# A change to a kernel

A Trainium2 kernel in Tile for eight cores. Each change is traced through the code before it is run; then its result is given, and at the end why.

## The inputs

From the reference program:

~~~python
D_MODEL = 1024
BATCH = 1
SEQ = 512
DEPTH = 1
HEAD_DIM = 64
N_HEADS_A = 8
N_HEADS_B = 8
DIL_PATTERNS = ((128, 1), (512, 4), (2048, 16))
BAND_BLOCK = 128
ROT_DIM = HEAD_DIM // 4
ROPE_THETA = 500000.0
NSA_GROUPS = 2
NSA_HPG = N_HEADS_B // NSA_GROUPS
CMP_LEN = 32
CMP_STRIDE = 16
CMP_HIDDEN = 4 * HEAD_DIM
SLC_BLOCK = 64
SLC_TOPK = 16
WIN = 512
Q_CHUNK = 128
D_FF = 2816
CONV_W = 3
ALPHA = (2 * DEPTH) ** 0.25
BETA = (8 * DEPTH) ** -0.25
LN_EPS = 1e-5
NEG = -1e30
MIX_WIDTH = (N_HEADS_A + N_HEADS_B) * HEAD_DIM
IN_SPLITS = (N_HEADS_A * HEAD_DIM,) * 3 + (N_HEADS_B * HEAD_DIM,) + (NSA_GROUPS * HEAD_DIM,) * 6 + (N_HEADS_B * 3,)
IN_WIDTH = sum(IN_SPLITS)
kernel_name = 'hybrid_dilated_nsa_convffn'
_first_inputs = setup_float32
_narrow_inputs = setup_float32
~~~

The reference program's inputs, by name, type and shape, before any split over the cores:

~~~text
x: bfloat16 [1, 512, 1024]
c: bfloat16 [1, 1024]
w_ada: bfloat16 [1, 1024, 6144]
b_ada: bfloat16 [1, 6144]
w_in: bfloat16 [1, 1024, 2840]
pe_cmp: bfloat16 [1, 32, 64]
w_ck1: bfloat16 [1, 2048, 256]
w_ck2: bfloat16 [1, 256, 64]
w_cv1: bfloat16 [1, 2048, 256]
w_cv2: bfloat16 [1, 256, 64]
w_o: bfloat16 [1, 1024, 1024]
ln1_g: bfloat16 [1, 1024]
ln1_b: bfloat16 [1, 1024]
w_up: bfloat16 [1, 1024, 5632]
conv_w: bfloat16 [1, 3, 2816]
conv_b: bfloat16 [1, 2816]
w_down: bfloat16 [1, 2816, 1024]
ln2_g: bfloat16 [1, 1024]
ln2_b: bfloat16 [1, 1024]
~~~

## The kernel

This version passes the check below.

~~~python
import contextlib
import ml_dtypes
import numpy as np
from concourse import mybir
import concourse.bass as bass
AF = mybir.ActivationFunctionType
OP = mybir.AluOpType
AX = mybir.AxisListType
BF = mybir.dt.bfloat16
F32 = mybir.dt.float32
G8 = [list(range(8))]
ALL = ("core_a", "core_b", "hbm")
NEG = -1e30
ALPHA = 2.0 ** 0.25
EPS = 1e-5
IA = 0.625
NB = 128 * 16
NF = 132
def input_shard_spec():
    return {
        "x": (None, ALL, None),
        "conv_w": (None, None, ALL),
        "conv_b": (None, ALL),
    }
def _consts():
    q = np.arange(128)[:, None]
    k = np.arange(128)[None, :]
    am = []
    for off in (0, 1, 2):
        dist = q - k + 128 * off
        ok = dist >= 0
        cnt = (ok & (dist <= 128)).astype(int) + (ok & (dist % 4 == 0)) + (ok & (dist % 16 == 0))
        am.append(np.choose(cnt, [NEG, 0.0, 8.875, 14.0625]))
    caus = np.where(q >= k, 0.0, NEG)
    cmpm = np.full((128, 4, 32), NEG)
    for t in range(4):
        cmpm[:, t, :31] = np.where(np.arange(31)[None] * 16 + 31 <= q + 128 * t, 0.0, NEG)
    eye = np.eye(128)
    mats = [eye, -eye, IA * eye, am[2], am[2], am[1], am[0], am[1].T, am[2].T, am[2].T, caus, caus.T, cmpm.reshape(128, 128)]
    mats.insert(7, am[0].T)
    cb = np.concatenate(mats, 1).astype(np.float32).astype(ml_dtypes.bfloat16)
    P2 = np.where((q % 64) == (k % 64), 0.5, 0.0).astype(np.float32)
    cb = np.concatenate([P2.view(ml_dtypes.bfloat16), cb], 1)
    inv = 1.0 / (500000.0 ** (np.arange(0, 16, 2, dtype=np.float32) / 16))
    pos = np.arange(4)[None, :, None] * 128 + np.arange(128)[:, None, None]
    ang = pos.astype(np.float32) * inv.astype(np.float32)
    cos, sin = np.cos(ang), np.sin(ang)
    cos2 = np.concatenate([cos, cos], -1).reshape(128, 64)
    sinS = np.concatenate([-sin, sin], -1).reshape(128, 64)
    valid = ((np.arange(4)[None] * 128 + np.arange(128)[:, None]) >= 31).astype(np.float32)
    cf = np.concatenate([cos2, sinS, valid], 1).astype(np.float32)
    return cb, cf
def kernel(tc, ins, outs):
    nc = tc.nc
    V, S, P, T, SP = nc.vector, nc.scalar, nc.gpsimd, nc.tensor, nc.sync
    cb_np, cf_np = _consts()
    cb_d = nc.inline_tensor(cb_np, name="kc_bf")
    cf_d = nc.inline_tensor(cf_np, name="kc_f32")
    out = outs[0][0]
    sync_dep = mybir.DependencyInfo(mybir.DependencyClass.Sync, mybir.DependencyReason.DATA)
    ET = mybir.EngineType
    with contextlib.ExitStack() as es:
        pool = es.enter_context(tc.sbuf_pool(name="sb", bufs=1))
        wk = es.enter_context(tc.sbuf_pool(name="wk", bufs=2))
        d16 = es.enter_context(tc.sbuf_pool(name="d16", bufs=3))
        b8 = es.enter_context(tc.sbuf_pool(name="b8", bufs=2))
        pp = es.enter_context(tc.psum_pool(name="ps", bufs=7))
        ppd = es.enter_context(tc.psum_pool(name="psd", bufs=1))
        def ps(shape, dt=F32):
            return pp.tile(shape, dt, name="ps", tag="ps")
        def big8(nm):
            return b8.tile([128, 8, 512], BF, name=nm, tag="big8")
        def load(eng, dst, src, after=None):
            d = eng.dma_start(out=dst, in_=src)
            if after is not None:
                tc.add_manual_dep(d.ins, after.ins.name, sync_dep, reason="bulk load behind an exchange")
            return d
        es.enter_context(tc.manual_schedule(engines={ET.PE, ET.DVE, ET.Activation, ET.SP}))
        small = ppd.tile([128, 512], F32, name="small")
        pdum = small[:, 0:384]
        psm = small[:, 400:416]
        ppe = small[:, 416:424].bitcast(BF)
        pr3 = small[:, 424:432].bitcast(BF)
        def warm(src, n):
            while n > 0:
                cols = min(n, 384)
                T.matmul(pdum[:, 0:cols], src[:, 0:128], src[:, 0:cols], start=True, stop=True)
                n -= cols
        def gather(dst_src, nm, pat, kind="repeat"):
            with tc.collective(replica_groups=G8, shared_outs=[d for d, _ in dst_src], sems=len(dst_src), stream=nm) as cc:
                incs = [cc.remote_dma_broadcast_einops(d, s, remote_sem=cc.sems[i], **{kind: pat})
                        for i, (d, s) in enumerate(dst_src)]
                for i, (d, s) in enumerate(dst_src):
                    cc.wait_inc(cc.sems[i], incs[i], acquire=[d])
        wjunk = pool.tile([128, 512], BF, name="wjunk")
        V.memset(wjunk[:], 0.03)
        epst = pool.tile([128, 2], F32, name="epst")
        V.memset(epst[:, 0:1], 0.0)
        V.memset(epst[:, 1:2], EPS)
        onesb = pool.tile([128, 128], BF, name="onesb")
        V.memset(onesb[:], 1.0)
        qk = {}
        for nm in ("qA", "kA", "qL", "kL", "qW", "kW"):
            qk[nm] = pool.tile([128, 512], BF, name=nm)
            P.memset(qk[nm][64:128], 0.0)
            if nm[0] == "k":
                P.memset(qk[nm][64:65], 1.0)
        xs = pool.tile([128, 512], BF, name="xs")
        xv = ins["x"][0].rearrange("r (h c) -> h r c", h=2)
        SP.dma_start(out=xs[0:64], in_=xv[0])
        SP.dma_start(out=xs[64:128], in_=xv[1])
        rows = pool.tile([14, 128], BF, name="rows")
        S.dma_start(out=rows[0:8], in_=ins["c"][0].rearrange("(k p) -> k p", p=128))
        pid = SP.partition_id()
        cb = pool.tile([128, NB], BF, name="cb")
        cf = pool.tile([128, NF], F32, name="cf")
        S.dma_start(out=cb[:, 0:384], in_=cb_d[:, 0:384])
        S.preload_act_table_set("natural_log_exp_and_others")
        wad = ins["w_ada"][0].rearrange("(k p) n -> p k n", p=128)
        wa1 = pool.tile([128, 8, 256], BF, name="wa1")
        SP.dma_start(out=wa1[:], in_=wad[:, :, bass.ds(pid * 256, 256)])
        wi = ins["w_in"][0].rearrange("(k p) n -> p k n", p=128)
        wins = d16.tile([128, 2, 8, 355], BF, name="wins", tag="d16")
        win, wsc = wins[:, 0], wins[:, 1]
        b2 = ins["b_ada"][0]
        SP.dma_start(out=rows[8:10], in_=b2[bass.ds(pid * 256, 256)].rearrange("(k p) -> k p", p=128))
        SP.dma_start(out=win[:, :, 0:96], in_=wi[:, :, bass.ds(pid * 96 + 2048, 96)])
        for b in range(4):
            SP.dma_start(out=win[:, :, 96 + b * 64 : 160 + b * 64], in_=wi[:, :, bass.ds(pid * 64 + b * 512, 64)])
        P2 = cb[:, 0:256].bitcast(F32)
        ck = cb[:, 256:]
        ident, negid, identA = ck[:, 0:128], ck[:, 128:256], ck[:, 256:384]
        amN, amT = ck[:, 384:896], ck[:, 896:1408]
        caus, causT = ck[:, 1408:1536], ck[:, 1536:1664]
        cmpm = ck[:, 1664:1792].rearrange("p (t n) -> p t n", t=4)
        cos2 = cf[:, 0:64].rearrange("p (t d) -> p t d", t=4)
        sinS = cf[:, 64:128].rearrange("p (t d) -> p t d", t=4)
        valid = cf[:, 128:132]
        def ln_stats(z, nm, between=None, st=None):
            mv = pool.tile([128, 2], F32, name=nm + "mv")
            pm = ps([128, 4])
            if st is None:
                st = pool.tile([128, 6], F32, name=nm + "st")
                V.bn_stats(st[:], z)
            T.matmul(pm[:, 0:2], P2, epst[:], start=True, stop=False)
            V.bn_aggr(mv[:], st[:])
            V.scalar_tensor_tensor(mv[:, 1:2], mv[:, 0:1], mv[:, 0:1], mv[:, 1:2], op0=OP.mult, op1=OP.add)
            T.matmul(pm[:, 0:2], P2, mv[:], start=False, stop=True)
            if between is not None:
                between()
            r = pool.tile([128, 4], F32, name=nm + "r")
            V.tensor_scalar(r[:, 2:3], pm[:, 0:1], pm[:, 0:1], pm[:, 1:2], op0=OP.mult, op1=OP.subtract)
            V.tensor_copy(r[:, 0:1], pm[:, 0:1])
            S.activation(r[:, 3:4], r[:, 2:3], AF.Ln, scale=-1.0)
            S.activation(r[:, 3:4], r[:, 3:4], AF.Exp, scale=-0.5)
            return r[:, 0:1], r[:, 3:4]
        def residual(z, ys, g, ax, st):
            cs_ = [slice(c * 256, c * 256 + 256) for c in range(2)]
            for op, c in ((0, 0), (1, 0), (0, 1), (2, 0), (1, 1), (2, 1)):
                zc = z[:, cs_[c]]
                if op == 0:
                    V.tensor_tensor(zc, ys[c][:, 0:256], g[:, cs_[c]], op=OP.mult)
                elif op == 1:
                    V.tensor_tensor(zc, zc, ax[:, cs_[c]], op=OP.add)
                else:
                    V.bn_stats(st[:, c], zc)
        def transposed(src, nm, scale=None):
            pt = [[ps([128, 128], BF) for _ in range(2)] for _ in range(2)]
            for h in range(2):
                for c in range(4):
                    T.transpose(pt[h][c // 2][:, c % 2 * 64 : c % 2 * 64 + 64], src[h * 64 : h * 64 + 64, c * 128 : c * 128 + 128],
                                ident[h * 64 : h * 64 + 64, h * 64 : h * 64 + 64])
            snd = pool.tile([128, 2, 4, 64], BF, name=nm + "snd")
            dst = big8(nm)
            last = []
            for h in range(2):
                for c in range(4):
                    kt = h * 4 + c
                    src_ = pt[h][c // 2][:, c % 2 * 64 : c % 2 * 64 + 64]
                    if scale is None:
                        if c % 2 == 0:
                            last.append((V.tensor_copy if c == 0 else S.copy)(
                                snd[:, h, c : c + 2].rearrange("p a b -> p (a b)"), pt[h][c // 2][:]))
                        continue
                    a, b = scale[0][:, kt : kt + 1], scale[1][:, kt : kt + 1]
                    if c < 2:
                        last.append(V.tensor_scalar(snd[:, h, c], src_, a, b, op0=OP.mult, op1=OP.add))
                    else:
                        last.append(S.activation(snd[:, h, c], src_, AF.Identity, bias=b, scale=a))
            gather([(dst[:, 4 * h : 4 * h + 4].rearrange("p k (r s) -> p k r s", r=8), snd[:, h]) for h in range(2)],
                   nm, "R p k s -> S p k R s")
            return dst, last
        mod = pool.tile([128, 48], F32, name="mod")
        def ada(w, n, boff, toff, nm):
            pm = ps([128, n])
            for i in range(n):
                for k in range(8):
                    T.matmul(pm[:, i : i + 1], w[:, k, i * 128 : i * 128 + 128], cs[:, k : k + 1], start=k == 0, stop=k == 7)
            my = pool.tile([128, n], F32, name=nm)
            V.tensor_tensor(my[:], pm[:], cT[:, boff : boff + n], op=OP.add)
            dst = mod[:, toff : toff + 8 * n]
            gather([(dst.rearrange("p (r n) -> p r n", n=n), my[:])], nm, "R p n -> S p R n")
        warm(wjunk, 4096)
        pr = ps([128, 16], BF)
        T.transpose(pr[:, 0:8], rows[0:8], ident[0:8, 0:8])
        cT = pool.tile([128, 14], F32, name="cT")
        ce = pool.tile([128, 8], F32, name="ce")
        cs = pool.tile([128, 8], BF, name="cs")
        def silu():
            V.tensor_copy(cT[:, 0:8], pr[:, 0:8])
            V.tensor_scalar(ce[:], cT[:, 0:8], -40.0, None, op0=OP.max)
            S.activation(ce[:], ce[:], AF.Exp, scale=-1.0)
            S.activation(ce[:], ce[:], AF.Ln, bias=1.0)
            S.activation(ce[:], ce[:], AF.Exp, scale=-1.0)
            V.tensor_tensor(cs[:], cT[:, 0:8], ce[:], op=OP.mult)
        mu, rs = ln_stats(xs[:], "l0", silu)
        warm(wjunk, 1536)
        xn = pool.tile([128, 512], BF, name="xn")
        V.tensor_scalar(xn[:], xs[:], mu, rs, op0=OP.subtract, op1=OP.mult)
        pr2 = ps([128, 16], BF)
        T.transpose(pr2[:, 0:10], rows[0:10], ident[0:10, 0:10])
        V.tensor_copy(cT[:, 8:10], pr2[:, 8:10])
        ada(wa1, 2, 8, 0, "ada1")
        uT, ev_u = transposed(xn, "uT")
        warm(wjunk, 5632)
        SP.dma_start(out=rows[10:14], in_=b2[bass.ds(pid * 512 + 2048, 512)].rearrange("(k p) -> k p", p=128))
        load(SP, win[:, :, 352:355], wi[:, :, bass.ds(pid * 3 + 2816, 3)], ev_u[-1])
        load(SP, cb[:, 384:], cb_d[:, 384:], ev_u[-1])
        SP.dma_start(out=cf[:], in_=cf_d[:, :])
        pet = pool.tile([16, 128], BF, name="pet")
        SP.dma_start(out=pet[:], in_=ins["pe_cmp"][0].rearrange("(a l) d -> a (l d)", l=2))
        sc1 = pool.tile([128, 8], F32, name="sc1")
        V.tensor_scalar(sc1[:], mod[:, 8:16], 1.0, None, op0=OP.add)
        sh1 = pool.tile([128, 8], BF, name="sh1")
        V.tensor_copy(sh1[:], mod[:, 0:8])
        brow = pool.tile([128, 355], BF, name="brow")
        P.memset(brow[:], 0.0)
        def fold_scale(lo, hi):
            for k in range(8):
                V.tensor_scalar(wsc[:, k, lo:hi], win[:, k, lo:hi], sc1[:, k : k + 1], None, op0=OP.mult)
        def fold_bias(lo, hi):
            pb = ps([1, 512])
            for k in range(8):
                T.matmul(pb[:, lo:hi], sh1[:, k : k + 1], win[:, k, lo:hi], start=k == 0, stop=k == 7)
            V.tensor_copy(brow[0:1, lo:hi], pb[:, lo:hi])
        def project(lo, hi, outs_, per):
            for h in range(2):
                for t in range(4):
                    for k in range(4 * h, 4 * h + 4):
                        T.matmul(outs_[t], uT[:, k, t * 128 : t * 128 + 128], wsc[:, k, lo:hi],
                                 start=k == 0 and t % per == 0, stop=False)
            for t in range(4):
                T.matmul(outs_[t], onesb[:], brow[:, lo:hi], start=False, stop=t % per == per - 1)
        nat = pool.tile([128, 4, 352], BF, name="nat")
        kvall = pool.tile([128, 4, 768], BF, name="kvall")
        fold_scale(0, 96)
        fold_bias(0, 96)
        fold_scale(96, 352)
        fold_bias(96, 352)
        pj = [ps([128, 2, 96]) for _ in range(2)]
        project(0, 96, [pj[t // 2][:, t % 2] for t in range(4)], 2)
        S.copy(nat[:, 0:2, 256:352], pj[0][:])
        ev_kv = S.copy(nat[:, 2:4, 256:352], pj[1][:])
        warm(wjunk, 1024)
        V.tensor_tensor(wsc[:, :, 352:355], win[:, :, 352:355], sc1[:].unsqueeze(2).to_broadcast([128, 8, 3]), op=OP.mult)
        for k in range(8):
            T.matmul(psm[0:1, 0:3], sh1[:, k : k + 1], win[:, k, 352:355], start=k == 0, stop=k == 7)
        V.tensor_copy(brow[0:1, 352:355], psm[0:1, 0:3])
        gather([(kvall[:].rearrange("p t (r f) -> p t r f", r=8), nat[:, :, 256:352])], "kv", "R p t f -> S p t R f")
        wcs = d16.tile([128, 2, 16, 256], BF, name="wcs", tag="d16")
        wc = {"ck": wcs[:, 0], "cv": wcs[:, 1]}
        for n1 in ("ck", "cv"):
            src = ins["w_%s1" % n1][0].rearrange("(k p) n -> p k n", p=128)
            for i in range(2):
                load(SP, wc[n1][:, 8 * i : 8 * i + 8], src[:, 8 * i : 8 * i + 8], ev_kv)
            wc[n1 + "2"] = pool.tile([128, 2, 64], BF, name="w2" + n1)
            load(SP, wc[n1 + "2"][:], ins["w_%s2" % n1][0].rearrange("(k p) n -> p k n", p=128), ev_kv)
        wa2 = big8("wa2")
        for i in range(2):
            load(SP, wa2[:, :, i * 256 : i * 256 + 256], wad[:, :, bass.ds(pid * 512 + 2048 + i * 256, 256)], ev_kv)
        wo = pool.tile([128, 8, 1024], BF, name="wo")
        for i in range(2):
            for hh in range(2):
                load(SP, wo[hh * 64 : hh * 64 + 64, 4 * i : 4 * i + 4],
                     ins["w_o"][0][hh * 512 + i * 256 : hh * 512 + i * 256 + 256].rearrange("(k p) n -> p k n", p=64), ev_kv)
        crow = pool.tile([4, 384], BF, name="crow")
        SP.dma_start(out=crow[0:3, 0:352], in_=ins["conv_w"][0])
        SP.dma_start(out=crow[3:4, 0:352], in_=ins["conv_b"][0:1])
        wup = pool.tile([128, 8, 704], BF, name="wup")
        wu = ins["w_up"][0].rearrange("(k p) n -> p k n", p=128)
        for at, off, n in ((0, 0, 352), (352, 2816 + 320, 32), (384, 2816, 320)):
            for kk in range(2):
                load(SP, wup[:, 4 * kk : 4 * kk + 4, at : at + n],
                     wu[:, 4 * kk : 4 * kk + 4, bass.ds(pid * 352 + off, n)], ev_kv)
        lnv = pool.tile([128, 4, 512], BF, name="lnv")
        for i, n1 in enumerate(("ln1_g", "ln1_b", "ln2_g", "ln2_b")):
            for hh in range(2):
                load(SP, lnv[hh * 64 : hh * 64 + 64, i], ins[n1][0:1, hh * 512 : hh * 512 + 512].partition_broadcast(64), ev_kv)
        wdn = [d16.tile([128, 8, 1024], BF, name="wdn%d" % t, tag="d16") for t in range(3)]
        wd = ins["w_down"][0].rearrange("(r f) n -> f r n", r=8)
        def load_down(pieces, after):
            for t, i in pieces:
                fs = 128 if t < 2 else 96
                load(SP, wdn[t][:fs, 2 * i : 2 * i + 2], wd[t * 128 : t * 128 + fs, 2 * i : 2 * i + 2], after)
        def rope(eng, tv, n, nm, t0=0):
            nt = tv.shape[1]
            a = pool.tile([128, nt, n, 16], F32, name=nm + "a")
            b = pool.tile([128, nt, n, 16], F32, name=nm + "b")
            cc_ = cos2[:, t0 : t0 + nt].unsqueeze(2).to_broadcast([128, nt, n, 16])
            ss_ = sinS[:, t0 : t0 + nt].unsqueeze(2).to_broadcast([128, nt, n, 16])
            eng.tensor_tensor(a[:], tv, cc_, op=OP.mult)
            eng.tensor_tensor(b[:, :, :, 0:8], tv[:, :, :, 8:16], ss_[:, :, :, 0:8], op=OP.mult)
            eng.tensor_tensor(b[:, :, :, 8:16], tv[:, :, :, 0:8], ss_[:, :, :, 8:16], op=OP.mult)
            eng.tensor_tensor(tv, a[:], b[:], op=OP.add)
        nat4 = nat[:, :, 0:256].rearrange("p t (b d) -> p t b d", d=64)
        def vaug(eng, src, nm):
            v = pool.tile([128, 4, 65], BF, name=nm)
            P.memset(v[:, :, 64:65], 1.0)
            eng.tensor_copy(v[:, :, 0:64], src)
            return v
        def tpose2(a, b=None):
            pt = ps([128, 2, 512], BF)
            for n, srcs in enumerate((a, b)):
                for t in range(4 if srcs is not None else 0):
                    T.transpose(pt[0:64, n, t * 128 : t * 128 + 128], srcs(t), ident)
            return pt[:, 0], pt[:, 1]
        class Head:
            def __init__(self, q, k, v, mask, maskT, nm):
                self.q, self.k, self.v, self.mask, self.maskT = q, k, v, mask, maskT
                self.mx = pool.tile([128, 4], BF, name=nm + "mx")
                self.pT = pool.tile([128, 4, 512], BF, name=nm + "pT")
            def maxima(self, i):
                n = (i + 1) * 128
                s1 = ps([128, 512])
                T.matmul(s1[:, 0:n], self.q[:, i * 128 : i * 128 + 128], self.k[:, 0:n], start=True, stop=False)
                self.mask(s1, i)
                V.reduce_max(self.mx[:, i : i + 1], s1[:, 0:n], axis=AX.X)
            def shift(self):
                m1 = ps([128, 4, 128])
                for i in range(4):
                    T.matmul(m1[64:65, i], self.mx[:, i : i + 1], negid, start=True, stop=True)
                S.copy(self.q[64:65], m1[64:65].rearrange("p a b -> p (a b)"))
            def weights(self, j):
                n = 512 - j * 128
                s2 = ps([128, 512])
                T.matmul(s2[:, 0:n], self.k[:, j * 128 : j * 128 + 128], self.q[:, j * 128 :], start=True, stop=False)
                self.maskT(s2, j)
                S.activation(self.pT[:, j, 0:n], s2[:, 0:n], AF.Exp, scale=0.125)
            def values(self):
                o = ps([128, 4, 65])
                for i in range(4):
                    for j in range(i + 1):
                        T.matmul(o[:, i], self.pT[:, j, (i - j) * 128 : (i - j) * 128 + 128], self.v[:, j], start=j == 0, stop=j == i)
                return o
        def a_mask(s, i):
            T.matmul(s[:, 0 : (i + 1) * 128], identA, amN[:, (3 - i) * 128 :], start=False, stop=True)
        def a_maskT(s, j):
            T.matmul(s[:, 0 : 512 - j * 128], identA, amT[:, 0 : 512 - j * 128], start=False, stop=True)
        def c_mask(s, i):
            T.matmul(s[:, i * 128 : i * 128 + 128], ident, caus, start=False, stop=True)
        def c_maskT(s, j):
            T.matmul(s[:, 0:128], ident, causT, start=False, stop=True)
        vsel = V.partition_id() // 4
        kvb = kvall[:].rearrange("p t (b x) -> p t b x", b=6)
        kvo = pool.tile([128, 4, 4, 64], BF, name="kvo")
        comb = pool.tile([128, 4, 128], BF, name="comb")
        pj = [ps([128, 2, 256]) for _ in range(2)]
        pj = [ps([128, 259]) for _ in range(4)]
        for t in range(4):
            for k in range(8):
                T.matmul(pj[t][:], uT[:, k, t * 128 : t * 128 + 128], wsc[:, k, 96:355], start=k == 0, stop=False)
            T.matmul(pj[t][:], onesb[:], brow[:, 96:355], start=False, stop=True)
            if t < 2:
                S.copy(nat[:, t, 0:256], pj[t][:, 0:256])
        rope(P, nat4[:, 0:2, 0:2, 0:16], 2, "rq0", 0)
        rope(P, nat4[:, 0:2, 3:4, 0:16], 1, "rb0", 0)
        T.transpose(ppe[:], pet[:], ident[0:16, 0:16])
        T.transpose(pr3[:, 0:14], rows[:], ident[0:14, 0:14])
        for j, b in enumerate((0, 2, 4, 1)):
            V.tensor_copy(kvo[:, :, j], kvb[:, :, b, bass.ds(vsel * 64, 64)])
        rope(V, kvo[:, :, 0:3, 0:16], 3, "rk")
        V.tensor_copy(nat[:, 2, 0:256], pj[2][:, 0:256])
        vs_ = vaug(V, kvb[:, :, 3, bass.ds(vsel * 64, 64)], "vs")
        vw_ = vaug(V, kvb[:, :, 5, bass.ds(vsel * 64, 64)], "vw")
        S.copy(nat[:, 3, 0:256], pj[3][:, 0:256])
        gate = pool.tile([128, 4, 3], F32, name="gate")
        for t in range(4):
            S.copy(gate[:, t], pj[t][:, 256:259])
        P.tensor_scalar(gate[:], gate[:], -40.0, None, op0=OP.max)
        S.copy(cT[:, 10:14], pr3[:, 10:14])
        pes = pool.tile([128, 16], BF, name="pes")
        S.copy(pes[:], ppe[:])
        cts = [pool.tile([128, 2, 8, 32], BF, name="ct%d" % a) for a in range(2)]
        for a in range(2):
            S.copy(cts[a][:, :, :, 31], pes[:].rearrange("p (h j) -> p h j", h=2))
        rope(V, nat4[:, 2:4, 0:2, 0:16], 2, "rq1", 2)
        rope(P, nat4[:, 2:4, 3:4, 0:16], 1, "rb1", 2)
        va = vaug(P, nat4[:, :, 2], "va")
        pts = ps([128, 2, 512], BF)
        for a, j in enumerate((0, 3)):
            for hh in range(2):
                for t in range(4):
                    T.transpose(pts[hh * 64 : hh * 64 + 64, a, t * 128 : t * 128 + 128], kvo[:, t, j], ident)
        def block_copies(eng, a):
            ptv = pts[:, a].rearrange("p (m j e) -> p j m e", m=32, e=2)
            for h in range(2):
                for e, rows_ in enumerate((slice(0, 64), slice(64, 128))):
                    eng(cts[a][rows_, h, :, 0:31], ptv[rows_, :, h : h + 31, e])
        ptL, ptW = tpose2(lambda t: kvo[:, t, 1], lambda t: kvo[:, t, 2])
        pq, _ = tpose2(lambda t: nat4[:, t, 0])
        pk, _ = tpose2(lambda t: nat4[:, t, 1])
        warm(wjunk, 384)
        V.tensor_copy(qk["kL"][0:64], ptL[0:64])
        V.tensor_copy(qk["qA"][0:64], pq[0:64])
        S.copy(qk["kA"][0:64], pk[0:64])
        V.tensor_copy(qk["kW"][0:64], ptW[0:64])
        for a in range(2):
            block_copies(S.copy, a)
        hA = Head(qk["qA"], qk["kA"], va, a_mask, a_maskT, "A")
        hL = Head(qk["qL"], qk["kL"], vs_, c_mask, c_maskT, "L")
        hW = Head(qk["qW"], qk["kW"], vw_, c_mask, c_maskT, "W")
        pq, _ = tpose2(lambda t: nat4[:, t, 3])
        V.tensor_copy(qk["qL"][0:64], pq[0:64])
        P.tensor_copy(qk["qW"][0:64], qk["qL"][0:64])
        for i in (3, 2, 1, 0):
            hA.maxima(i)
        for i in (3, 2):
            hL.maxima(i)
        hA.shift()
        for i in (1, 0):
            hL.maxima(i)
        hW.maxima(3)
        ph = ps([128, 4, 64])
        def hidden(a, n1):
            for m in range(2):
                w = wc[n1][:, :, m * 128 : m * 128 + 128]
                for k in range(16):
                    T.matmul(ph[:, 2 * a + m, 0:32], w[:, k], cts[a][:, k // 8, k % 8], start=k == 0, stop=k == 15)
        for i in (3, 2):
            hA.weights(i)
        hW.maxima(2)
        hidden(0, "ck")
        hL.shift()
        for i in (1, 0):
            hW.maxima(i)
        hidden(1, "cv")
        hW.shift()
        pbs = pool.tile([128, 4], F32, name="pbs")
        V.tensor_copy(pbs[:], ph[:, :, 31])
        ha = pool.tile([128, 4, 31], F32, name="ha")
        V.tensor_tensor(ha[:], ph[:, :, 0:31], pbs[:].unsqueeze(2).to_broadcast([128, 4, 31]), op=OP.add)
        hz = pool.tile([128, 4, 31], F32, name="hz")
        hf, zf = ha[:].rearrange("p a b -> p (a b)"), hz[:].rearrange("p a b -> p (a b)")
        V.tensor_tensor(zf, hf, hf, op=OP.mult)
        V.scalar_tensor_tensor(zf, zf, 1.0 / 0.044715, hf, op0=OP.add, op1=OP.mult)
        c2 = 2.0 * 0.7978845608028654 * 0.044715
        V.tensor_scalar(zf, zf, -40.0 / c2, None, op0=OP.max)
        S.activation(zf, zf, AF.Exp, scale=-c2)
        S.activation(zf, zf, AF.Ln, bias=1.0)
        S.activation(zf, zf, AF.Exp, scale=-1.0)
        ada(wa2, 4, 10, 16, "ada2")
        for i in (1, 0):
            hA.weights(i)
        hT = pool.tile([128, 4, 31], BF, name="hT")
        V.tensor_tensor(hT[:].rearrange("p a b -> p (a b)"), hf, zf, op=OP.mult)
        for i in (3, 2, 1, 0):
            hL.weights(i)
        warm(wjunk, 128)
        pkv = ps([128, 128])
        for m in range(2):
            T.matmul(pkv[0:64, 0:31], wc["ck2"][:, m], hT[:, m], start=m == 0, stop=m == 1)
        for m in range(2):
            T.matmul(pkv[0:31, 64:128], hT[:, 2 + m], wc["cv2"][:, m], start=m == 0, stop=m == 1)
        kcc = pool.tile([128, 32], BF, name="kcc")
        P.memset(kcc[:], 0.0)
        vcc = pool.tile([32, 65], BF, name="vcc")
        P.memset(vcc[:, 64:65], 1.0)
        V.tensor_copy(kcc[0:64, 0:31], pkv[0:64, 0:31])
        V.tensor_copy(vcc[0:31, 0:64], pkv[0:31, 64:128])
        warm(wjunk, 512)
        S.activation(gate[:], gate[:], AF.Exp, scale=-1.0)
        S.activation(gate[:], gate[:], AF.Ln, bias=1.0)
        S.activation(gate[:], gate[:], AF.Exp, scale=-1.0)
        s1 = ps([128, 4, 32])
        T.matmul(s1[:].rearrange("p a b -> p (a b)"), ident, cmpm[:].rearrange("p a b -> p (a b)"), start=True, stop=False)
        for i in range(4):
            T.matmul(s1[:, i], qk["qL"][:, i * 128 : i * 128 + 128], kcc[:], start=False, stop=i == 3)
        oA = hA.values()
        s2 = ps([128, 512])
        T.matmul(s2[0:31], kcc[:, 0:31], qk["qL"][:], start=True, stop=False)
        for i in range(4):
            T.matmul(s2[0:31, i * 128 : i * 128 + 128], cmpm[:, i, 0:31], ident, start=False, stop=False)
        for i in (3, 2, 1, 0):
            hW.weights(i)
        mxc = pool.tile([128, 4], F32, name="mxc")
        V.reduce_max(mxc[:], s1[:, :, 0:31], axis=AX.X)
        dgc = pool.tile([128, 4, 128], BF, name="dgc")
        for i in range(4):
            (V if i < 3 else P).tensor_scalar(dgc[:, i], negid, mxc[:, i : i + 1], None, op0=OP.mult)
        V.tensor_tensor(gate[:, :, 0], gate[:, :, 0], valid, op=OP.mult)
        rd = pool.tile([128, 4], F32, name="rdA")
        V.reciprocal(rd[:], oA[:, :, 64])
        V.tensor_tensor(comb[:, :, 0:64], oA[:, :, 0:64], rd[:].unsqueeze(2).to_broadcast([128, 4, 64]), op=OP.mult)
        T.matmul(s2[0:31], onesb[:, 0:31], dgc[:].rearrange("p a b -> p (a b)"), start=False, stop=True)
        pTc = pool.tile([32, 512], BF, name="pTc")
        oL = hL.values()
        S.activation(pTc[0:31], s2[0:31], AF.Exp, scale=0.125)
        oW = hW.values()
        o3 = ps([128, 4, 65])
        for i in range(4):
            T.matmul(o3[:, i], pTc[0:31, i * 128 : i * 128 + 128], vcc[0:31], start=True, stop=True)
        acc = pool.tile([128, 3, 4, 64], F32, name="acc")
        def gate_weight(o, gi):
            w = pool.tile([128, 4], F32, name="gw%d" % gi)
            V.reciprocal(w[:], o[:, :, 64])
            V.tensor_tensor(w[:], w[:], gate[:, :, gi], op=OP.mult)
            return w
        def gated(o, w, src, dst):
            for t in range(4):
                V.scalar_tensor_tensor(dst[:, t], o[:, t, 0:64], w[:, t : t + 1], src[:, t], op0=OP.mult, op1=OP.add)
        wl = gate_weight(oL, 1)
        V.tensor_tensor(acc[:, 0], oL[:, :, 0:64], wl[:].unsqueeze(2).to_broadcast([128, 4, 64]), op=OP.mult)
        ww = gate_weight(oW, 2)
        w3 = gate_weight(o3, 0)
        for t in range(4):
            S.activation(acc[:, 2, t], o3[:, t, 0:64], AF.Copy, scale=w3[:, t : t + 1])
        gated(oW, ww, acc[:, 0], acc[:, 1])
        for t in (0, 2):
            V.tensor_tensor(comb[:, t : t + 2, 64:128], acc[:, 1, t : t + 2], acc[:, 2, t : t + 2], op=OP.add)
        modb = pool.tile([128, 48], BF, name="modb")
        P.tensor_copy(modb[:, 16:48], mod[:, 16:48])
        gb = pool.tile([128, 2, 512], F32, name="gb")
        for i, off in enumerate((16, 40)):
            pgb = ps([128, 512])
            for k in range(8):
                h, c = divmod(k, 4)
                T.matmul(pgb[h * 64 : h * 64 + 64, c * 128 : c * 128 + 128],
                         modb[:, off + k : off + k + 1].to_broadcast([128, 64]), ident, start=True, stop=True)
            S.copy(gb[:, i], pgb[:])
        warm(wjunk, 1152)
        pt = ps([128, 512], BF)
        for t in range(4):
            T.transpose(pt[:, t * 128 : t * 128 + 128], comb[:, t], ident)
        osnd = pool.tile([128, 8, 64], BF, name="osnd")
        ev_o = V.tensor_copy(osnd[:].rearrange("p a b -> p (a b)"), pt[:])
        oT = pool.tile([128, 8, 64], BF, name="oT")
        gather([(oT[:], osnd[:])], "oT", "R p S f -> S p R f", "rearrange")
        ax = pool.tile([128, 512], F32, name="ax")
        P.tensor_scalar(ax[:], xs[:], ALPHA, None, op0=OP.mult)
        sc2 = pool.tile([128, 8], F32, name="sc2")
        P.tensor_scalar(sc2[:], mod[:, 32:40], 1.0, None, op0=OP.add)
        cw = pool.tile([128, 3, 4], F32, name="cw")
        for t in range(3):
            fs = 128 if t < 2 else 96
            pc = ps([128, 4], BF)
            T.transpose(pc[:fs], crow[:, t * 128 : t * 128 + fs], ident[0:4, 0:4])
            V.tensor_copy(cw[:fs, t], pc[:fs])
        load_down([(0, i) for i in range(4)] + [(1, i) for i in range(2)], ev_o)
        warm(osnd[:].rearrange("p a b -> p (a b)"), 1152)
        ys = [ps([128, 256]) for _ in range(2)]
        for c in range(2):
            for r in range(8):
                for h in range(2):
                    o = h * 512 + c * 256
                    T.matmul(ys[c][h * 64 : h * 64 + 64], oT[:, r], wo[:, r, o : o + 256], start=r == 0, stop=r == 7)
        z = pool.tile([128, 512], F32, name="z1")
        st = pool.tile([128, 2, 6], F32, name="l1st")
        residual(z, ys, gb[:, 0], ax, st)
        warm(oT[:].rearrange("p a b -> p (a b)"), 2048)
        mu, rs = ln_stats(None, "l1", st=st)
        warm(oT[:].rearrange("p a b -> p (a b)"), 2304)
        x1 = pool.tile([128, 512], F32, name="x1")
        V.scalar_tensor_tensor(x1[:], z[:], mu, lnv[:, 0], op0=OP.subtract, op1=OP.mult)
        V.scalar_tensor_tensor(x1[:], x1[:], rs, lnv[:, 1], op0=OP.mult, op1=OP.add)
        mu, rs = ln_stats(x1[:], "l2")
        warm(oT[:].rearrange("p a b -> p (a b)"), 1920)
        xn2 = pool.tile([128, 512], BF, name="xn2")
        V.tensor_scalar(xn2[:], x1[:], mu, rs, op0=OP.subtract, op1=OP.mult)
        ax1 = pool.tile([128, 512], F32, name="ax1")
        P.tensor_scalar(ax1[:], x1[:], ALPHA, None, op0=OP.mult)
        u2, ev_u2 = transposed(xn2, "u2", (sc2, mod[:, 24:32]))
        load_down([(1, 2), (1, 3)] + [(2, i) for i in range(4)], ev_u2[-1])
        S.preload_act_table_set("gelu_apprx_tanh_and_others")
        warm(xn2, 3456)
        FS = (128, 128, 96)
        pgs = [ps([128, 512]) for _ in range(3)]
        pvs = [ps([128, 512]) for _ in range(3)]
        y2 = ps([128, 512])
        def up(dst, at, ks=range(8)):
            for k in ks:
                T.matmul(dst, wup[:, k, at : at + dst.shape[0]], u2[:, k], start=k == 0, stop=k == 7)
        gls, hrs = [], []
        cvs = []
        def gelu(t):
            gl = pool.tile([128, 512], BF, name="gl%d" % t)
            S.activation(gl[: FS[t]], cvs[t][: FS[t]], AF.Gelu_apprx_tanh)
            gls.append(gl)
        for t in range(3):
            fs = FS[t]
            pg = pgs[t]
            if t == 0:
                for ks in (range(4), range(4, 8)):
                    for tt in (0, 1):
                        up(pgs[tt][:], tt * 128, ks)
            elif t == 2:
                up(pg[:], t * 128)
            cv = wk.tile([128, 512], F32, name="cv")
            S.activation(cv[:fs], pg[:fs], AF.Identity, bias=cw[:fs, t, 3:4], scale=cw[:fs, t, 2:3])
            V.scalar_tensor_tensor(cv[:fs, 1:], pg[:fs, 0:511], cw[:fs, t, 1:2], cv[:fs, 1:], op0=OP.mult, op1=OP.add)
            V.scalar_tensor_tensor(cv[:fs, 2:], pg[:fs, 0:510], cw[:fs, t, 0:1], cv[:fs, 2:], op0=OP.mult, op1=OP.add)
            cvs.append(cv)
            if t > 0:
                gelu(t - 1)
        gelu(2)
        for t in range(3):
            fs = FS[t]
            hs = pool.tile([128, 8, 64], BF, name="hs%d" % t)
            hf_ = hs[:].rearrange("p a b -> p (a b)")
            if t < 2:
                up(pvs[t][:], 384 + t * 128)
                V.tensor_tensor(hf_, gls[t][:], pvs[t][:], op=OP.mult)
            else:
                V.tensor_tensor(hf_[64:96], gls[t][64:96], pgs[2][96:128], op=OP.mult)
                for k in range(8):
                    for h in range(2):
                        T.matmul(pvs[t][h * 64 : h * 64 + 64, 0:256], wup[:, k, 640:704], u2[:, k, h * 256 : h * 256 + 256],
                                 start=k == 0, stop=k == 7)
                for h in range(2):
                    c = slice(h * 256, h * 256 + 256)
                    V.tensor_tensor(hf_[0:64, c], gls[t][0:64, c], pvs[t][h * 64 : h * 64 + 64, 0:256], op=OP.mult)
            hr = pool.tile([128, 8, 64], BF, name="hr%d" % t)
            gather([(hr[:fs], hs[:fs])], "hr%d" % t, "R p S f -> S p R f", "rearrange")
            hrs.append(hr)
        S.preload_act_table_set("natural_log_exp_and_others")
        y2b = ps([128, 512])
        y2s = (y2, y2b)
        for t in range(3):
            fs = FS[t]
            for c in range(2):
                for r in range(8):
                    for h in range(2):
                        o = h * 512 + c * 256
                        T.matmul(y2s[c][h * 64 : h * 64 + 64, 0:256], hrs[t][:fs, r], wdn[t][:fs, r, o : o + 256],
                                 start=t == 0 and r == 0, stop=t == 2 and r == 7)
        z2 = pool.tile([128, 512], F32, name="z2")
        st = pool.tile([128, 2, 6], F32, name="l3st")
        residual(z2, y2s, gb[:, 1], ax1, st)
        mu, rs = ln_stats(None, "l3", st=st)
        res = pool.tile([128, 2, 256], BF, name="res")
        fin = [pool.tile([128, 8, 256], BF, name="fin%d" % c) for c in range(2)]
        for c in range(2):
            cs_ = slice(c * 256, c * 256 + 256)
            V.scalar_tensor_tensor(z2[:, cs_], z2[:, cs_], mu, lnv[:, 2, cs_], op0=OP.subtract, op1=OP.mult)
            V.scalar_tensor_tensor(res[:, c], z2[:, cs_], rs, lnv[:, 3, cs_], op0=OP.mult, op1=OP.add)
            gather([(fin[c][:], res[:, c])], "fin%d" % c, "R p f -> S p R f")
        ov = out.rearrange("(R r) (h c) -> h r R c", r=64, h=2)
        for c in range(2):
            cs_ = slice(c * 256, c * 256 + 256)
            SP.dma_start(out=ov[0, :, :, cs_], in_=fin[c][0:64])
            S.dma_start(out=ov[1, :, :, cs_], in_=fin[c][64:128])
~~~

## The check

Each version is built for the chip and then run in the instruction-level simulator with its race detector on. The run must end, and the outputs must be finite and agree with the reference within bounds. A version can fail by a data race, a semaphore race, a deadlock, NaN or inf, wrong values, a read of memory that it has not written, or a refusal by the build. The simulator fills memory that was never written with NaN and refuses most reads of bytes that still belong to an earlier tile. Tile gives a tile its slot at its first write; tiles of one tag take their slots in the order in which the code first writes them, while other ready work may be reordered; a deadlock over slots is found when the kernel is built.

## Change 1, to the kernel above

~~~diff
--- before.py
+++ after.py
@@ -3,6 +3,8 @@
 import numpy as np
 from concourse import mybir
 import concourse.bass as bass
+from concourse.libnrt import PhysicalAddress
+from concourse.replica_groups import get_dma_mask_from_physical, logical_to_physical_core_id
 AF = mybir.ActivationFunctionType
 OP = mybir.AluOpType
 AX = mybir.AxisListType
@@ -92,6 +94,20 @@
                         for i, (d, s) in enumerate(dst_src)]
                 for i, (d, s) in enumerate(dst_src):
                     cc.wait_inc(cc.sems[i], incs[i], acquire=[d])
+        def to_rank0(dst, src, nm):
+            with tc.collective(replica_groups=G8, shared_outs=[dst[:]], sems=1, stream=nm) as cc:
+                for arm in tc.SwitchCoreId([ET.Pool]):
+                    rank = arm.logical % 8
+                    first = arm.logical - rank
+                    def place(r):
+                        phys = logical_to_physical_core_id(first + r, arm.node_id_4)
+                        return PhysicalAddress.from_phys(phys, node_id=arm.node_id_4)
+                    to = place(0)
+                    cc.remote_dma(dst[:, rank], src, remote_sem=cc.sems[0], pid=to.pnc, routing_id=to.rid,
+                                  dma_engine_mask=get_dma_mask_from_physical(arm.pa.phys, to.phys))
+                    if rank == 0:
+                        total = sum(get_dma_mask_from_physical(place(r).phys, to.phys).bit_count() for r in range(8))
+                        cc.wait_inc(cc.sems[0], total, acquire=[dst[:]])
         wjunk = pool.tile([128, 512], BF, name="wjunk")
         V.memset(wjunk[:], 0.03)
         epst = pool.tile([128, 2], F32, name="epst")
@@ -652,7 +668,7 @@
             cs_ = slice(c * 256, c * 256 + 256)
             V.scalar_tensor_tensor(z2[:, cs_], z2[:, cs_], mu, lnv[:, 2, cs_], op0=OP.subtract, op1=OP.mult)
             V.scalar_tensor_tensor(res[:, c], z2[:, cs_], rs, lnv[:, 3, cs_], op0=OP.mult, op1=OP.add)
-            gather([(fin[c][:], res[:, c])], "fin%d" % c, "R p f -> S p R f")
+            to_rank0(fin[c], res[:, c], "fin%d" % c)
         ov = out.rearrange("(R r) (h c) -> h r R c", r=64, h=2)
         for c in range(2):
             cs_ = slice(c * 256, c * 256 + 256)
~~~

### Trace

1. The diff, in order.
 - Hunk 1 imports `PhysicalAddress`, `get_dma_mask_from_physical` and `logical_to_physical_core_id`.
 - Hunk 2 adds `to_rank0(dst, src, nm)`: one collective with one semaphore, a `tc.SwitchCoreId([ET.Pool])` with an arm per core, one `remote_dma` per arm into `dst[:, rank]`, and a `wait_inc` only under `if rank == 0`.
 - Hunk 3 replaces the last `gather` of `res[:, c]` into `fin[c]` with `to_rank0(fin[c], res[:, c], "fin%d" % c)`, for c = 0 and 1. Touched are `fin0` and `fin1` ([128, 8, 256] bf16 each), `res` ([128, 2, 256] bf16) and two streams. No PSUM bank, pool tag or shape changes.

2. Shapes and addresses. `dst[:, rank]` of `fin[c]` is [128, 256] bf16, 512 bytes in each of 128 partitions; `src` is `res[:, c]`, also [128, 256] bf16. Rank 0 fills column block 0, rank 3 block 3, rank 7 block 7, so the eight writers cover rank 0's 8 x 256 columns once with no overlap. The old pattern `"R p f -> S p R f"` put sender R's [p, f] at `[p, R, f]`, the same layout. The store view `"(R r) (h c) -> h r R c"` with r=64 still fits: partitions 0 to 63 are half h=0, and R is the middle dim. Does rank 0 hold the right numbers? Yes in layout: block R holds the rows of core R.

3. Operand legality. Source and destination are both SBUF, with no cast. The Trainium skill says a DMA cannot touch PSUM, and none is touched here. `fin[c]` is a bufs=1 pool tile with its own name, and the two tiles existed before, so space does not grow. Each tile has one set of landings in the kernel, so a remote landing cannot meet an older reader of the same tile.

4. Semaphore count on rank 0. The wait is `total = sum(get_dma_mask_from_physical(place(r).phys, to.phys).bit_count() for r in range(8))`, and each sender passes `dma_engine_mask=get_dma_mask_from_physical(arm.pa.phys, to.phys)`. For r = 0, 3 and 7, the mask in the sum is the mask that the sender's arm passes, if `arm.pa.phys` equals `place(rank).phys`. Does each engine bit give one increment? The body of `remote_dma` is not printed. The Trainium skill's DMA page says each participating engine's last descriptor is a strongly ordered +1 write, landing after that engine's data, which agrees with counting mask bits. No mismatch follows from the printed lines. With one `sems=1` stream per c, increments for `fin0` and `fin1` go to separate collectives, so neither wait can be met by the other's arrivals, so far as the printed lines show.

5. Deadlock. On rank 0, Pool sends block 0 of `fin0`, then waits for all senders of `fin0`, then sends block 0 of `fin1`. Ranks 1 to 7 send and call no `wait_inc`. Of data, sender 7's `fin1` needs only its own `res[:, 1]`. Rank 0's own contribution goes out before its wait. Vector work on rank 0 for c = 1, `V.scalar_tensor_tensor(res[:, c], ...)`, does not need Pool. No cycle appears.

6. Source lifetime. `res[:, 0]` and `res[:, 1]` are written once each and not written again, so a send still in flight at the end meets no overwrite. Rank 0's `acquire=[dst[:]]` orders its reads after all eight landings. That part closes.

7. Readers of `fin` on ranks 1 to 7. The lines after the loop are unchanged and stand outside any core switch: `SP.dma_start(out=ov[0, :, :, cs_], in_=fin[c][0:64])` and `S.dma_start(out=ov[1, :, :, cs_], in_=fin[c][64:128])`. All eight cores run them. Who writes `fin[c]` on core 3? Tracing the sends: `place(0)` is the target in every arm, including core 3's, so the only SBUF written is that of rank 0 of its group (`first + 0`).

8. Another writer of core 3's `fin0`, under that name? `fin` appears in its allocation, in the call, and in the two stores. No memset, copy or local DMA touches it. `shared_outs=[dst[:]]` names it as an output of the collective for dependencies, but it moves no byte. Before the change, the broadcast with destination pattern `"S p R f"` wrote every core's copy, so the removed line was the sole producer on cores 1 to 7.

9. First trip on core 3, c = 0. SP reads partitions 0 to 63 of `fin0`, 64 x 8 x 256 elements; all were never written on that core. ScalarE's queue does the same for partitions 64 to 127. Trip c = 1 repeats it with `fin1`. Core 7 is the same. On core 0 all four reads are of landed data. The reads on cores 1 to 7 do not depend on timing: no schedule supplies the bytes.

10. Could these reads be harmless? The printed code gives no output placement and no line limiting the check to core 0's `out`. The check says outputs must be finite, that memory never written holds NaN, and that a read of unwritten memory fails. If only core 0's tensor were compared and a plain DMA were allowed to carry unwritten bytes, the values would agree. That rests on an unseen line; the unwritten reads rest on the printed lines.

11. Weighing. Shapes, rank 0's count, order and lifetime close, with the internals of `remote_dma` left open. The remaining fault is certain on every schedule: seven of eight cores store `fin0` and `fin1` without any writer. The forecast is a read of never-written memory, which would otherwise surface as NaN in those cores' outputs. The main doubt is whether those cores' stores count in the check.

Verdict before the run: it reads memory that it has not written, or goes out of bounds (chance of passing: 32 in 100).

### Result

The version read memory that it had not written, or went out of bounds.

~~~text
concourse.bass_interp.WorkerFailure: Worker process crashed during simulation: 2 (exit code 1), 3 (exit code 1), 4 (exit code 1), 5 (exit code 1), 6 (exit code 1), 7 (exit code 1), 8 (exit code 1)
Worker 2 raised RuntimeError: Attempt to read data for sbuf tensor fin0_1339 (id: 125) accessed memory that's uninitialized
(The other workers' errors are in this exception's `raised`, and on stderr.)
~~~

## Trying a fix

Steps 7 to 9 found this fault. The message's `fin0_1339` is likely `fin0`; workers 2 to 8 are seven, matching the cores besides rank 0 if numbered from 1. In this fix the stores run only where `fin` lands, so both loops' stores go under a rank-0 arm.

~~~diff
--- before.py
+++ after.py
@@ -671,6 +671,8 @@
             to_rank0(fin[c], res[:, c], "fin%d" % c)
         ov = out.rearrange("(R r) (h c) -> h r R c", r=64, h=2)
-        for c in range(2):
-            cs_ = slice(c * 256, c * 256 + 256)
-            SP.dma_start(out=ov[0, :, :, cs_], in_=fin[c][0:64])
-            S.dma_start(out=ov[1, :, :, cs_], in_=fin[c][64:128])
+        for arm in tc.SwitchCoreId([ET.SP, ET.Activation]):
+            if arm.logical % 8 == 0:
+                for c in range(2):
+                    cs_ = slice(c * 256, c * 256 + 256)
+                    SP.dma_start(out=ov[0, :, :, cs_], in_=fin[c][0:64])
+                    S.dma_start(out=ov[1, :, :, cs_], in_=fin[c][64:128])
~~~

Cores 1 to 7 no longer read `fin0` or `fin1`, while rank 0 still waits through `acquire=[dst[:]]` before its four stores. The new risks are a switch over two engines with seven empty arms, and an output that only rank 0 writes: if the check compares every core's `out`, the others hold NaN. Since the change sends results to rank 0 alone, a comparison of that output alone is more likely. Chance of passing: 73 in 100.

The patched version passed the check.

The run confirms that storing only on rank 0 removes the unwritten reads, and that the check accepts no store from the other seven cores; it was not run on a chip. The patch cures the fault and gives up those cores' `out`. It does not show how the check treats that output. "both loops' stores" is wrong: one loop, `for c in range(2):`, holds both store lines.

## Why change 1 failed

The check fails a version with a store that reads SBUF memory it has not written, on any core. Declaring a tile in `shared_outs` moves no bytes, so it gives a store nothing to read. Before the change the broadcast's `"S p R f"` pattern filled `fin[c]` on every core, which protected the unswitched stores.

On a chip the failing version's stores would simply carry leftover SBUF bytes into seven cores' outputs. Neither it nor the patched version gives those cores the result. Whether that harms anyone depends on which core's output is consumed, which is not printed.

The trace in hindsight. The forecast was right. Steps 7 to 9 decided it. Step 5 is false in "Pool sends block 0 of `fin0`, then waits for all senders": `cc.wait_inc` by default executes nothing and holds no engine; later accesses to `dst` wait for the count. After the join, the cores whose arm announces none are padded up to it, so their stores are released with no data landed. Its finding of no cycle still stands. Step 4's count rested on the body of `remote_dma`, which is not printed; the patched version keeps those lines and passes, which settles it for the simulator. Step 10's doubt is settled in part: the other cores' reads do fail. The patched version's pass also shows that a missing result on those cores is not held against it, without showing why.

To carry over. When a broadcast is narrowed to one receiver, list every reader of the destination tile on the other cores: a store left outside the core switch still runs there, and needs either another writer of the tile on that core or a place under the receiver's arm.
